# A change to a kernel

A Trainium2 kernel in Tile. Each change is traced through the code before it is run; then its result is given, and at the end why.

## The inputs

From the reference program:

~~~python
D_MODEL = 1024
BATCH = 1
SEQ = 512
DEPTH = 2
GRID_W = 64
CTX_LEN = 256
CONV_WIDTH = 512
CONV_K = 31
N_HEADS = 8
QK_DIM = 64
V_DIM = 2 * QK_DIM
ATTN_WIDTH = N_HEADS * V_DIM
QK_COLS = N_HEADS * 2 * QK_DIM
D_FF = 4 * D_MODEL
ROPE_BASE = 10000.0
N_FREQ_AXIS = QK_DIM // 4
Q_BLOCK = 128
EPS = 1e-6
CONV_OFF = 0
Q_OFF = CONV_OFF + 2 * CONV_WIDTH
K_OFF = Q_OFF + QK_COLS
V_OFF = K_OFF + QK_COLS
GATE_OFF = V_OFF + ATTN_WIDTH
IN_COLS = GATE_OFF + 2 * D_MODEL
kernel_name = "hybrid_conformer_diffattn_dit_block"
_drawn_inputs = setup_inputs
def setup_inputs(seed: int = 0) -> dict:
    key = jax.random.key(seed)
    ks = jax.random.split(key, 26)
    f = jnp.float32
    nrm = lambda k, shape, s: (jax.random.normal(k, shape, f) * s).astype(f)
    return {
        "x": nrm(ks[0], (BATCH, SEQ, D_MODEL), 1.0),
        "c": nrm(ks[1], (BATCH, D_MODEL), 1.0),
        "ctx": nrm(ks[2], (BATCH, CTX_LEN, D_MODEL), 1.0),
        "c_ctx": nrm(ks[3], (D_MODEL,), 1.0),
        "w_ada": nrm(ks[4], (DEPTH, D_MODEL, 6 * D_MODEL), 0.5 * D_MODEL ** -0.5),
        "b_ada": nrm(ks[5], (DEPTH, 6 * D_MODEL), 0.02),
        "norm1_g": 1.0 + nrm(ks[6], (DEPTH, D_MODEL), 0.02),
        "w_in": nrm(ks[7], (DEPTH, D_MODEL, IN_COLS), D_MODEL ** -0.5),
        "b_gate": nrm(ks[8], (DEPTH, 2 * D_MODEL), 0.02),
        "q_norm_g": 1.0 + nrm(ks[9], (DEPTH, QK_DIM), 0.02),
        "k_norm_g": 1.0 + nrm(ks[10], (DEPTH, QK_DIM), 0.02),
        "lam_q": nrm(ks[11], (DEPTH, 2, QK_DIM), 0.1),
        "lam_k": nrm(ks[12], (DEPTH, 2, QK_DIM), 0.1),
        "attn_norm_g": 1.0 + nrm(ks[13], (DEPTH, V_DIM), 0.02),
        "w_dw": nrm(ks[14], (DEPTH, CONV_K, CONV_WIDTH), CONV_K ** -0.5),
        "b_dw": nrm(ks[15], (DEPTH, CONV_WIDTH), 0.02),
        "conv_ln_g": 1.0 + nrm(ks[16], (DEPTH, CONV_WIDTH), 0.02),
        "conv_ln_b": nrm(ks[17], (DEPTH, CONV_WIDTH), 0.02),
        "w_conv_out": nrm(ks[18], (DEPTH, CONV_WIDTH, D_MODEL), CONV_WIDTH ** -0.5),
        "w_attn_out": nrm(ks[19], (DEPTH, ATTN_WIDTH, D_MODEL), ATTN_WIDTH ** -0.5),
        "w_out": nrm(ks[20], (DEPTH, D_MODEL, D_MODEL), D_MODEL ** -0.5),
        "norm2_g": 1.0 + nrm(ks[21], (DEPTH, D_MODEL), 0.02),
        "w_mlp1": nrm(ks[22], (DEPTH, D_MODEL, D_FF), D_MODEL ** -0.5),
        "w_mlp2": nrm(ks[23], (DEPTH, D_FF, D_MODEL), D_FF ** -0.5),
    }
def setup_inputs(seed=0):
    import zlib
    import numpy as np
    out = dict(_drawn_inputs(seed))
    spreads = {}
    factors = {'norm1_g': 8.0,
     'b_gate': 8.0,
     'q_norm_g': 8.0,
     'k_norm_g': 8.0,
     'lam_q': 6.775,
     'lam_k': 5.47,
     'attn_norm_g': 8.0,
     'b_dw': 8.0,
     'conv_ln_g': 8.0,
     'conv_ln_b': 8.0,
     'norm2_g': 4.277}
    for name, (base, spread) in spreads.items():
        noise = np.random.default_rng([zlib.crc32(name.encode()), seed]).standard_normal(out[name].shape)
        drawn = base * np.exp(spread * noise) if base else spread * noise
        out[name] = __import__('jax').numpy.asarray(drawn.astype(out[name].dtype))
    for name, factor in factors.items():
        out[name] = (out[name] * factor).astype(out[name].dtype)
    return out
~~~

## The kernel

This version passes the check below. Parts that the changes do not touch are left out, as marked.

~~~python
import math
from contextlib import ExitStack
import concourse.bass as bass
import concourse.tile as tile
from concourse import mybir
from concourse._compat import with_exitstack
F32 = mybir.dt.float32
F32R = mybir.dt.float32r
AF = mybir.ActivationFunctionType
ALU = mybir.AluOpType
AX = mybir.AxisListType
P = 128
D = 1024
KT = D // P
SEQ = 512
CTX = 256
NT = SEQ + CTX
NTT = NT // P
DEPTH = 2
H = 8
QK = 64
CW = 512
CT = CW // P
TAPS = 31
PAD = TAPS // 2
FF = 4096
EPS = 1e-6
Q_OFF = 2 * CW
K_OFF = Q_OFF + D
V_OFF = K_OFF + D
G_OFF = V_OFF + D
ZW = PAD + SEQ + PAD + CTX + PAD
ZC = PAD + SEQ + PAD
C_ID, C_ONE, C_COS, C_SIN, C_SGN, C_END = 0, 128, 256, 512, 768, 896
R_BADA, R_N1, R_N2, R_BG, R_BDW, R_LNG, R_LNB, R_ANG, R_C, R_CC, R_END = (
    0, 48, 56, 64, 80, 84, 88, 92, 93, 101, 109)
LAT = slice(0, SEQ)
CTXS = slice(SEQ, NT)
def f32(ap):
    return ap.bitcast(F32)
# ... lines 41 to 47 left out
):
    nc = tc.nc
    PSUM = bass.MemoryType.PSUM
    DRAM = bass.MemoryType.DRAM
    cpool = ctx.enter_context(tc.tile_pool(name="cpool", bufs=1))
    lpool = ctx.enter_context(tc.tile_pool(name="lpool", bufs=2))
    wpool = ctx.enter_context(tc.tile_pool(name="wpool", bufs=2))
    hpool = ctx.enter_context(tc.tile_pool(name="hpool", bufs=1))
    spool = ctx.enter_context(tc.tile_pool(name="spool", bufs=2))
    dpool = ctx.enter_context(tc.tile_pool(name="dpool", bufs=1, space=DRAM))
    psA = ctx.enter_context(tc.tile_pool(name="psA", bufs=2, space=PSUM))
    def mm_tile(name):
        return psA.tile([P, 512], F32, tag="mm", name=name)
    def split(hi, lo, src, lo_eng=None):
        nc.scalar.activation(out=hi, in_=src, func=AF.Copy)
        (lo_eng or nc.vector).tensor_tensor(out=lo, in0=src, in1=f32(hi), op=ALU.subtract)
    def raw_slab(src, name):
        r = state["tp"].tile([P, KT, 256], F32, tag="raw", name=name, bufs=state["nraw"])
        nc.sync.dma_start(r, src)
        return r
    def load_slab(src, name, shape=(KT, 256), lo_eng=None):
        r = state["tp"].tile([P, *shape], F32, tag="raw", name=f"r_{name}", bufs=state["nraw"])
        if isinstance(src, (list, tuple)):
            for dst, s in src:
                nc.sync.dma_start(r[:, :, dst], s)
        else:
            state["load"] = nc.sync.dma_start(r, src)
        hi = wpool.tile([P, *shape], F32R, tag="whi", name=f"h_{name}")
        lo = wpool.tile([P, *shape], F32R, tag="wlo", name=f"l_{name}")
# ... lines 77 to 80 left out
    def rows(src, col0, ncols):
        return src[:, col0 : col0 + ncols].rearrange("(k p) n -> p k n", p=P)
    def mm3(ps, st, mv, first, last):
        (sh, sl), (mh, ml) = st, mv
        nc.tensor.matmul(ps, sh, mh, start=first, stop=False)
        nc.tensor.matmul(ps, sh, ml, start=False, stop=False)
        nc.tensor.matmul(ps, sl, mh, start=False, stop=last)
    def fm_block(ps, w, m0, a, toks, nk=KT, lo_last=False):
        if lo_last:
# ... lines 90 to 100 left out
    cst = cpool.tile([P, C_END], F32, name="cst")
# ... lines 102 to 106 left out
    mhalf = cpool.tile([P, 8], F32, name="mhalf")
    nc.gpsimd.memset(mhalf, -0.5)
    xs_d = [dpool.tile([P, KT, NT], F32, name=f"xs_d{i}") for i in range(DEPTH)]
    at_d = [dpool.tile([H, P, NT], F32, name=f"at_d{i}") for i in range(DEPTH)]
    state = {}
    first = {}
    def qk_slab(i, h, lo_eng=None):
        return load_slab([(slice(0, P), rows(w_in[i], Q_OFF + h * P, P)),
                          (slice(P, 256), rows(w_in[i], K_OFF + h * P, P))], f"wqk{i}_{h}",
                         lo_eng=lo_eng)
    def v_slab(i, pr, lo_eng=None):
        return load_slab(rows(w_in[i], V_OFF + 256 * pr, 256), f"wv{i}_{pr}", lo_eng=lo_eng)
    def layer_params(i):
        L = {}
        mi = state["mi"]
        sm = state["tp"].tile([P, 512], F32, tag="t2k", bufs=3, name=f"sm{i}")
# ... lines 123 to 127 left out
        both = lpool.tile([P, 2, P], F32, tag="cols", name=f"cols{i}")
# ... lines 129 to 131 left out
        gr = lpool.tile([P, 2, QK], F32, tag="gr", name=f"gr{i}", bufs=1)
# ... lines 133 to 135 left out
        tC = lpool.tile([P, 4, 2, QK], F32, tag="tC", name=f"tC{i}", bufs=1)
        tS = lpool.tile([P, 4, 2, QK], F32, tag="tS", name=f"tS{i}", bufs=1)
# ... lines 138 to 149 left out
        lq = lpool.tile([2, QK], F32, tag="lq", name=f"lq{i}", bufs=1)
        lk = lpool.tile([2, QK], F32, tag="lk", name=f"lk{i}", bufs=1)
# ... lines 152 to 154 left out
        ls = lpool.tile([2, 1], F32, tag="ls", name=f"ls{i}", bufs=1)
# ... lines 156 to 159 left out
        nlam = lpool.tile([P, 1], F32, tag="nlam", name=f"nlam{i}")
        nc.vector.tensor_scalar(nlam, ps[:, 0:1], -lam_init, None, ALU.add)
        L["nlam"] = nlam
        ag = lpool.tile([P, 1], F32, tag="ag", name=f"ag{i}")
        nc.vector.tensor_scalar(ag, cols[:, R_ANG : R_ANG + 1], 1.0 - lam_init, None, ALU.mult)
        L["ag"] = ag
        L["ad"] = lpool.tile([P, 2, 48], F32, tag="ad", name=f"ad{i}")
        L["A1"] = lpool.tile([P, 2, KT], F32, tag="A1", name=f"A1{i}")
        L["A2"] = lpool.tile([P, 2, KT], F32, tag="A2", name=f"A2{i}")
        return L
    def ada_slab(i, L, s):
# ... lines 171 to 177 left out
        sb = state["tp"].tile([P, 512], F32, tag="t2k", bufs=3, name=f"adasb{i}_{s}")[:, :256]
# ... lines 179 to 192 left out
    def ada_gain(L, which, ks=slice(0, KT)):
        par, r0, nm = ((1, R_N1, "A1"), (4, R_N2, "A2"))[which]
        for s in range(2):
            nc.vector.scalar_tensor_tensor(
                out=L[nm][:, s, ks], in0=L["ad"][:, s, par * KT + ks.start : par * KT + ks.stop],
                scalar=1.0, in1=L["cols"][:, r0 + ks.start : r0 + ks.stop],
                op0=ALU.add, op1=ALU.mult)
    def rstd_bcast(colsum, n, scale, name, extra=None, eng=None):
        ms = spool.tile([P, 8], F32, tag="ms", name=f"ms_{name}")
# ... lines 202 to 208 left out
        dg = spool.tile([P, 4, P], F32, tag="dg", name=f"dg_{name}", bufs=1)
# ... lines 210 to 212 left out
    def bcast(ps, dg, n):
        nc.tensor.matmul(ps[:, : n * P], ones, dg[:, :n, :].rearrange("p t d -> p (t d)"),
                         start=True, stop=True)
    def norm_mod(xt, acc, toks, s, A, sh, hh, hl, name):
        mi = state["mi"]
        n = (toks.stop - toks.start) // P
        W = n * P
# ... lines 220 to 227 left out
        for k in range(KT):
            u = state["xp"].tile([P, 512], F32, tag="u", bufs=3, name=f"nu_{name}_{k}")
# ... lines 230 to 240 left out
    def sumsq(acc, xt, k, toks, name):
        if k == 0:
            nc.scalar.activation(out=acc[:, toks], in_=xt[:, k, toks], func=AF.Square)
        else:
            sq = state["xp"].tile([P, 512], F32, tag="u", bufs=3, name=f"nsq_{name}_{k}")
            W = toks.stop - toks.start
            nc.scalar.activation(out=sq[:, :W], in_=xt[:, k, toks], func=AF.Square)
            nc.vector.tensor_tensor(out=acc[:, toks], in0=acc[:, toks], in1=sq[:, :W], op=ALU.add)
    xpool = tc.tile_pool(name="xpool0", bufs=1, side="right", reuse_waits="tile")
    xp = xpool.__enter__()
    mpool = tc.tile_pool(name="mi0", bufs=2, space=PSUM)
    mp = mpool.__enter__()
    state["mi"] = lambda name: mp.tile([P, 512], F32, tag="mi", name=name)
    state["tp"], state["nraw"] = xp, 4
    XN = xp.tile([P, KT, NT], F32, tag="XN", name="XN0")
    X = xp.tile([P, KT, NT], F32, tag="X", name="X0")
    stp_ = tc.tile_pool(name="stage", bufs=4, reuse_waits="tile")
    stp = stp_.__enter__()
    xns = [stp.tile([P, D], F32, tag="xn", name=f"xn{t}", bufs=2) for t in range(NTT)]
    xrs = []
    for t in range(NTT):
        xr = stp.tile([P, D], F32, tag="xr", name=f"xr{t}", bufs=4)
        src = x[0, t * P : t * P + P, :] if t < 4 else ctx_in[0, (t - 4) * P : (t - 3) * P, :]
        nc.sync.dma_start(xr, src)
        xrs.append(xr)
        if t == 1:
            L = layer_params(0)
    w_qk = qk_slab(0, 0, nc.gpsimd)
    def flip(dst, src, t, name):
        for h in range(2):
            ps = mm_tile(f"{name}_{h}")
            for k in range(4):
                nc.tensor.transpose(ps[:, k * P : k * P + P],
                                    src[:, (4 * h + k) * P : (4 * h + k + 1) * P], ident)
            o = dst[:, 4 * h : 4 * h + 4, t * P : t * P + P]
            i_ = ps.rearrange("p (k d) -> p k d", k=4)
            if h == 0:
                nc.scalar.activation(out=o, in_=i_, func=AF.Copy)
            else:
                nc.vector.tensor_copy(o, i_)
    rs = spool.tile([P, 8], F32, tag="rs", name="rs", bufs=1)
# ... lines 282 to 290 left out
    cvec = cpool.tile([P, KT, 32], F32, name="cvec")
    nc.gpsimd.memset(cvec, 0.0)
    sg = spool.tile([P, 16], F32, tag="sg", name="sg", bufs=1)
# ... lines 294 to 298 left out
    hh = hpool.tile([P, KT, NT], F32R, tag="hh", name="h1h_0")
    hl = hpool.tile([P, KT, NT], F32R, tag="hl", name="h1l_0")
    ps_qk = [mm_tile(f"qk0_0_{t}") if t < 2 else
             mp.tile([P, 512], F32, tag="q0", name=f"qk0_0_{t}", bufs=4) for t in range(NTT)]
    def qk_part(k):
        for t in range(NTT):
            ts = slice(t * P, t * P + P)
            mm3(ps_qk[t][:, :256], (hh[:, k, ts], hl[:, k, ts]),
                (w_qk[0][:, k, :], w_qk[1][:, k, :]), k == 0, k == KT - 1)
# ... lines 308 to 328 left out
    def turn_tile(name):
        return mp.tile([P, 512], F32, tag="q0", name=name, bufs=4)
    for i in range(DEPTH):
        last = i == DEPTH - 1
        groups = [LAT] if last else [LAT, CTXS]
        halves = [slice(0, 256), slice(256, 512)] + ([] if last else [CTXS])
        qt_n = 4 if last else NTT
        nv = SEQ if last else NT
        cols = L["cols"]
        wi = w_in[i]
        qpool = tc.tile_pool(name=f"qpool{i}", bufs=2, side="right", reuse_waits="tile")
        qp = qpool.__enter__()
        apool = tc.tile_pool(name=f"apool{i}", bufs=2, reuse_waits="tile")
        ap = apool.__enter__()
        state["tp"], state["nraw"] = ap, 1
        def tp_tile(name):
            return pX.tile([P, 512], F32, tag="tp", name=name)
        def hst(k, t):
            s = slice(t * P, t * P + P)
            return hh[:, k, s], hl[:, k, s]
        zt = [None] * CT
        Z = None
        def conv_a(s):
            nonlocal Z
            if Z is None:
                Z = qp.tile([P, CT, ZW], F32, tag="qk", name=f"z{i}")
                for z0 in (0, PAD + SEQ, ZC + CTX):
                    nc.gpsimd.memset(Z[:, :, z0 : z0 + PAD], 0.0)
            w = load_slab(rows(wi, 256 * s, 256), f"wca{i}_{s}")
            for m in range(2):
                cc = 2 * s + m
                z = zt[cc] = Z[:, cc]
                for g in groups:
                    W = g.stop - g.start
                    ps = mm_tile(f"ca{i}_{cc}_{g.start}")
                    fm_block(ps[:, :W], w, m * P, lambda k: (hh[:, k], hl[:, k]), g)
                    z0 = PAD if g is LAT else ZC
                    nc.scalar.activation(out=z[:, z0 : z0 + W], in_=ps[:, :W], func=AF.Copy)
                    yield 5.3 if g is LAT else 2.7
        def conv_g(s):
            w = load_slab(rows(wi, CW + 256 * s, 256), f"wcg{i}_{s}")
            for m in range(2):
                cc = 2 * s + m
                for g in groups:
                    W = g.stop - g.start
                    ps = mm_tile(f"cg{i}_{cc}_{g.start}")
                    fm_block(ps[:, :W], w, m * P, lambda k: (hh[:, k], hl[:, k]), g)
                    z0 = PAD if g is LAT else ZC
                    sgt = ap.tile([P, 768], F32, tag="e0", name=f"sg{i}_{cc}_{g.start}", bufs=2)
                    nc.scalar.activation(out=sgt[:, :W], in_=ps[:, :W], func=AF.Sigmoid)
                    zz = zt[cc][:, z0 : z0 + W]
                    nc.vector.tensor_tensor(out=zz, in0=zz, in1=sgt[:, :W], op=ALU.mult)
                    yield 5.3 if g is LAT else 2.7
        wg = {}
        def gate_slab(half, s):
            wg[half, s] = load_slab(rows(wi, G_OFF + half * D + 256 * s, 256),
                                    f"wg{i}_{half}_{s}", lo_eng=nc.gpsimd)
        def conv_g1_ahead():
            g = conv_g(1)
            yield next(g)
            gate_slab(1, 0)
            yield from g
            gate_slab(1, 1)
        QKt, Vt = {}, {}
        hq = QK // 2
        def qk_head(h):
            pre = first.pop("ps") if h == 0 else []
            w = first.pop("w") if h == 0 else qk_slab(i, h)
            QA = qp.tile([P, 6, NT], F32R, tag="qk", name=f"qk{i}_{h}")
            QH, QL = QA[:, 0:4], QA[:, 4:6]
            R = ap.tile([P, NTT, 4], F32, tag="rqk", name=f"rqk{i}_{h}")
            QKt[h] = QH, QL, R
            def project(t):
                given = t < len(pre)
                ps = pre[t] if given else mm_tile(f"qk{i}_{h}_{t}")
                for k in range(0 if given else KT):
                    mm3(ps[:, :256], hst(k, t), (w[0][:, k], w[1][:, k]), k == 0, k == KT - 1)
                rw = ap.tile([P, 4, QK], F32, tag="rw", name=f"rw{i}_{h}_{t}", bufs=4)
                nc.scalar.activation(out=rw, in_=ps[:, :256].rearrange("p (g d) -> p g d", g=4),
                                     func=AF.Copy)
                sq = ap.tile([P, 4, QK], F32, tag="sc", name=f"sq{i}_{h}_{t}", bufs=4)
# ... lines 410 to 417 left out
                d = ap.tile([P, 4, 2, QK], F32, tag="dup", name=f"dup{i}_{h}_{t}", bufs=3)
                if t < 4:
                    a = ap.tile([P, 4, QK], F32, tag="sc", name=f"ra{i}_{h}_{t}", bufs=4)
                    b = ap.tile([P, 4, QK], F32, tag="sc", name=f"rb{i}_{h}_{t}", bufs=4)
                    v4 = rw.rearrange("p (s m) d -> p s m d", s=2)
                    bv = b.rearrange("p (s m) d -> p s m d", s=2)
                    nc.gpsimd.tensor_tensor(
                        out=a.rearrange("p (s m) d -> p s m d", s=2), in0=v4,
                        in1=L["tC"][:, t].unsqueeze(2).to_broadcast([P, 2, 2, QK]), op=ALU.mult)
                    for lo, o in ((0, hq), (hq, 0)):
                        nc.gpsimd.tensor_tensor(
                            out=bv[:, :, :, lo : lo + hq], in0=v4[:, :, :, o : o + hq],
                            in1=L["tS"][:, t, :, lo : lo + hq].unsqueeze(2)
                            .to_broadcast([P, 2, 2, hq]), op=ALU.mult)
                    nc.vector.tensor_tensor(
                        out=d, in0=a.unsqueeze(2).to_broadcast([P, 4, 2, QK]),
                        in1=b.unsqueeze(2).to_broadcast([P, 4, 2, QK]), op=ALU.add)
                else:
                    for s in range(2):
                        nc.gpsimd.tensor_tensor(
                            out=d[:, 2 * s : 2 * s + 2],
                            in0=rw[:, 2 * s : 2 * s + 2].unsqueeze(2).to_broadcast([P, 2, 2, QK]),
                            in1=L["gr"][:, s].unsqueeze(1).unsqueeze(1)
                            .to_broadcast([P, 2, 2, QK]), op=ALU.mult)
                return d
            def turn(t, d):
                nm = f"qkT{i}_{h}_{t}"
                tp = turn_tile(nm) if turn_tile else mm_tile(nm)
                for g in range(4):
                    nc.tensor.transpose(tp[:, g * P : g * P + P],
                                        d[:, g].rearrange("p a d -> p (a d)"), ident)
                tpv = tp.rearrange("p (g d) -> p g d", g=4)
                ts = slice(t * P, t * P + P)
                nc.scalar.activation(out=QH[:, :, ts], in_=tpv, func=AF.Copy)
                nc.vector.tensor_tensor(out=QL[:, :, ts], in0=tpv[:, 0:2],
                                        in1=f32(QH[:, 0:2, ts]), op=ALU.subtract)
                nc.vector.tensor_tensor(out=QH[QK:, 2:4, ts], in0=tpv[QK:, 2:4],
                                        in1=f32(QH[QK:, 2:4, ts]), op=ALU.subtract)
            def ctx_keys():
                ps = mm_tile(f"kc{i}_{h}")
                fm_block(ps[:, :CTX], w, P, lambda k: (hh[:, k], hl[:, k]), CTXS)
                kc = ap.tile([P, 4, QK], F32, tag="sc", name=f"kc{i}_{h}", bufs=4)
                kc = kc.rearrange("p g d -> p (g d)")
                nc.scalar.activation(out=kc, in_=ps[:, :CTX], func=AF.Copy)
                return kc
            def ctx_norm(kc):
                tp = mm_tile(f"kcT{i}_{h}")
                for j in range(2):
                    nc.tensor.transpose(tp[:, j * P : j * P + P], kc[:, j * P : j * P + P], ident)
                rw = ap.tile([P, 4, QK], F32, tag="rw", name=f"rwc{i}_{h}", bufs=4)
                nc.scalar.activation(out=rw, in_=tp[:, :256].rearrange("p (g d) -> p g d", g=4),
                                     func=AF.Copy)
                sq = ap.tile([P, 4, QK], F32, tag="sc", name=f"sqc{i}_{h}", bufs=4)
                nc.scalar.activation(out=sq, in_=rw, func=AF.Square)
                r = R[:, 4]
                nc.vector.tensor_reduce(out=r, in_=sq, axis=AX.X, op=ALU.add)
                nc.gpsimd.tensor_scalar(r, r, 64.0 * EPS, None, ALU.add)
                nc.gpsimd.tensor_tensor(out=r, in0=r, in1=mhalf[:, :4], op=ALU.pow)
                nc.vector.tensor_tensor(out=rw, in0=rw, in1=r.unsqueeze(2).to_broadcast([P, 4, QK]),
                                        op=ALU.mult)
                d = ap.tile([P, 4, 2, QK], F32, tag="dup", name=f"dupc{i}_{h}", bufs=3)
                nc.gpsimd.tensor_tensor(
                    out=d, in0=rw.unsqueeze(2).to_broadcast([P, 4, 2, QK]),
                    in1=L["gr"][:, 1].unsqueeze(1).unsqueeze(1).to_broadcast([P, 4, 2, QK]),
                    op=ALU.mult)
                return d
            def ctx_turn(d):
                tp = mm_tile(f"kcD{i}_{h}")
                for g in range(4):
                    nc.tensor.transpose(tp[:, g * P : g * P + P],
                                        d[:, g].rearrange("p a d -> p (a d)"), ident)
                tpv = tp.rearrange("p (j m d) -> p m j d", j=2, m=2)
                o = QH[:, 2:4, CTXS].rearrange("p m (j d) -> p m j d", j=2)
                nc.scalar.activation(out=o, in_=tpv, func=AF.Copy)
                nc.vector.tensor_tensor(out=o[QK:], in0=tpv[QK:], in1=f32(o[QK:]),
                                        op=ALU.subtract)
            done = []
            for t in range(qt_n):
                done.append((t, project(t)))
                yield 2.7
                if t >= 2:
                    turn(*done.pop(0))
                    yield 0.5
            if last:
                kc = ctx_keys()
                yield 2.7
                turn(*done.pop(0))
                yield 0.5
                d = ctx_norm(kc)
                yield 0.3
                late.append(lambda: turn(*done.pop(0)))
                late.append(lambda: ctx_turn(d))
            else:
                for _ in range(2):
                    late.append(lambda: turn(*done.pop(0)))
        late = []
        def with_late(gen):
            old, late[:] = list(late), []
            for c_ in gen:
                yield c_
                if old:
                    old.pop(0)()
                    yield 0.5
            for f_ in old:
                f_()
                yield 0.5
        def v_pair(pr):
            w = first.pop("v") if pr == 0 and "v" in first else v_slab(i, pr)
            vs = []
            for j in range(2):
                vs.append((ap.tile([P, NTT, P], F32R, tag="vh", name=f"vh{i}_{pr}_{j}", bufs=4),
                           ap.tile([P, NTT, P], F32R, tag="vl", name=f"vl{i}_{pr}_{j}", bufs=4)))
                Vt[2 * pr + j] = vs[j]
            for t in range(NTT):
                ps = mm_tile(f"v{i}_{pr}_{t}")
                for k in range(KT):
                    mm3(ps[:, :256], hst(k, t), (w[0][:, k, :], w[1][:, k, :]),
                        k == 0, k == KT - 1)
                for j in range(2):
                    split(vs[j][0][:, t, :], vs[j][1][:, t, :], ps[:, j * P : j * P + P])
                yield 2.7
        def attend(h):
            QH, QL, R = QKt[h]
            vh, vl = Vt[h]
            U = {}
            def scores(t):
                u, j = t // 2, t % 2
                lat = u < 2
                nk, kb = (NTT, 0) if lat else (2, 4)
                nkey = nk * P
                if j == 0:
                    ng = 2 if lat else 1
                    U[u] = dict(
                        nk=nk, kb=kb, gw=nk // ng,
                        wT=[[ap.tile([P, 3, 256], F32R, tag=tg, name=f"{tg}{i}_{h}_{u}_{g}",
                                     bufs=3) for tg in ("wth", "wtl")] for g in range(ng)],
                        es2=ap.tile([P, 2], F32, tag="es2", name=f"es2{i}_{h}_{u}"))
                nm = f"{i}_{h}_{t}"
                ts = slice(t * P, t * P + P)
                es = []
                st = ap.tile([P, 8], F32, tag="st", name=f"st{nm}", bufs=4)
                for m in range(2):
                    S = pS.tile([P, 768], F32, tag="S", name=f"S{nm}_{m}")
                    for lo, hi in ((0, 512), (512, 768)):
                        lo = max(lo, kb * P)
                        if hi <= lo:
                            continue
                        o = slice(lo - kb * P, hi - kb * P)
                        nc.tensor.matmul(S[:, o], QH[:, m, ts], QH[:, 2 + m, lo:hi],
                                         start=True, stop=False)
                        nc.tensor.matmul(S[:, o], QL[:, m, ts], QH[:, 2 + m, lo:hi],
                                         start=False, stop=True)
                    nc.vector.tensor_reduce(out=st[:, m : m + 1], in_=S[:, :nkey], axis=AX.X,
                                            op=ALU.max, negate=True)
                    nc.gpsimd.tensor_tensor(out=st[:, m : m + 1], in0=st[:, m : m + 1],
                                            in1=R[:, t, m : m + 1], op=ALU.mult)
                    e = ap.tile([P, 768], F32, tag=f"e{m}", name=f"e{m}{nm}", bufs=2 - m)
                    nc.scalar.activation(out=e[:, :nkey], in_=S[:, :nkey], func=AF.Exp,
                                         scale=R[:, t, m : m + 1], bias=st[:, m : m + 1],
                                         accum_out=st[:, 2 + m : 3 + m])
                    es.append(e)
                nc.vector.reciprocal(st[:, 4:5], st[:, 3:4])
                nc.vector.tensor_scalar(st[:, 5:6], st[:, 4:5], st[:, 2:3], L["nlam"],
                                        ALU.mult, ALU.mult)
                nc.gpsimd.tensor_tensor(out=st[:, 6:7], in0=st[:, 2:3], in1=st[:, 2:3],
                                        op=ALU.mult)
                nc.gpsimd.tensor_scalar(U[u]["es2"][:, j : j + 1], st[:, 6:7], EPS, None, ALU.mult)
                nc.vector.scalar_tensor_tensor(
                    out=es[0][:, :nkey], in0=es[1][:, :nkey], scalar=st[:, 5:6],
                    in1=es[0][:, :nkey], op0=ALU.mult, op1=ALU.add)
                W[t] = es[0]
            def turn(t):
                u, j = t // 2, t % 2
                wt, gw = W.pop(t), U[u]["gw"]
                js = slice(j * P, j * P + P)
                for g, (th, tl) in enumerate(U[u]["wT"]):
                    tp = tp_tile(f"wT{i}_{h}_{t}_{g}")
                    for q in range(gw):
                        kk = g * gw + q
                        nc.tensor.transpose(tp[:, q * P : q * P + P],
                                            wt[:, kk * P : kk * P + P], ident)
                    split(th[:, :gw, js], tl[:, :gw, js],
                          tp[:, : gw * P].rearrange("p (q d) -> p q d", q=gw))
            def values(u):
                d = U[u]
                nk, kb, gw = d["nk"], d["kb"], d["gw"]
                av = pX.tile([P, 512], F32, tag="av", name=f"av{i}_{h}_{u}")
                for kk in range(nk):
                    th, tl = d["wT"][kk // gw]
                    q = kk % gw
                    mm3(av[:, :256], (vh[:, kb + kk, :], vl[:, kb + kk, :]),
                        (th[:, q, :], tl[:, q, :]), kk == 0, kk == nk - 1)
                sq = ap.tile([P, 256], F32, tag="osq", name=f"osq{i}_{h}_{u}", bufs=1)
                nc.scalar.activation(out=sq, in_=av[:, :256], func=AF.Square)
                uo = ap.tile([P, 256], F32, tag="uo", name=f"uo{i}_{h}_{u}")
                nc.scalar.activation(out=uo, in_=av[:, :256], func=AF.Copy, scale=L["ag"])
                d["sq"], d["uo"], d["av"] = sq, uo, av
            def finish1(u):
                d = U[u]
                pc = d["av"][:, 256:258]
                for j in range(2):
                    nc.tensor.matmul(pc[:, j : j + 1], d["sq"][:, j * P : j * P + P],
                                     ones[:, 0:1], start=True, stop=True)
                d["dg"] = rstd_bcast(pc, 2, 1.0 / P, f"o{i}_{h}_{u}", extra=d["es2"],
                                     eng=nc.gpsimd)
            def finish2(u):
                d = U.pop(u)
                rb = d["av"]
                bcast(rb, d["dg"], 2)
                nc.vector.tensor_tensor(out=d["uo"], in0=d["uo"], in1=rb[:, :256], op=ALU.mult)
                nc.sync.dma_start(at_d[i][h, :, 256 * u : 256 * u + 256], d["uo"])
            W = {}
            nt = qt_n
            todo = []
            for t in range(nt):
                scores(t)
                yield 2.7 if t < 4 else 0.9
                todo.append((0.7 if t < 4 else 0.25, turn, t))
                if t % 2:
                    todo += [(2.0 if t < 4 else 0.7, values, t // 2), (0.45, finish1, t // 2),
                             (0.45, finish2, t // 2)]
                if t == 0:
                    continue
                for _ in range(2):
                    if len(todo) > 1:
                        c_, f_, a_ = todo.pop(0)
                        f_(a_)
                        yield c_
            carry.extend(todo)
        carry = []
        def drain(gen):
            for _ in gen:
                pass
        def chain_(*gens):
            for g in gens:
                yield from g
        def with_carry(gen):
            old, carry[:] = list(carry), []
            for n, cst_ in enumerate(gen):
                yield cst_
                for _ in range(2):
                    if old:
                        c_, f_, a_ = old.pop(0)
                        f_(a_)
                        yield c_
            for c_, f_, a_ in old:
                f_(a_)
                yield c_
        def rest_of(steps):
            for c_, f_, a_ in steps:
                f_(a_)
                yield c_ + 1.0
        def merge(main, fill, ratio):
            due = 0.0
            for cst_ in main:
                due += cst_ * ratio
                while fill is not None and due > 0:
                    try:
                        due -= next(fill)
                    except StopIteration:
                        fill = None
            if fill is not None:
                drain(fill)
        def part(gen, n):
            for _ in range(n):
                c_ = next(gen, None)
                if c_ is None:
                    return
                yield c_
        head0, v0 = qk_head(0), v_pair(0)
        if last:
            drain(part(head0, 2))
            drain(part(v0, 1))
            for _ in range(2):
                drain(part(head0, 1))
                drain(part(v0, 1))
                drain(part(head0, 1))
            drain(part(v0, 1))
            drain(part(head0, 2))
            drain(part(v0, 1))
            drain(part(head0, 1))
            drain(part(v0, 1))
        else:
            drain(part(head0, 2))
            drain(part(v0, 2))
            for _ in range(NTT - 2):
                drain(part(head0, 1))
                drain(part(v0, 1))
                drain(part(head0, 1))
        drain(head0)
        drain(v0)
        turn_tile = None
        for pl in early:
            pl.__exit__(None, None, None)
        pspool = tc.tile_pool(name=f"psS{i}", bufs=2, space=PSUM, reuse_waits="tile")
        pS = pspool.__enter__()
        psx = tc.tile_pool(name=f"psX{i}", bufs=1, space=PSUM, reuse_waits="tile")
        pX = psx.__enter__()
        att_cost = 18.6 if last else 23.5
        vgen = None
        for h in range(H):
            fill, fc = [], 0.0
            if h + 1 < H:
                qk = qk_head(h + 1)
                if h == 0 and late:
                    qk = with_late(qk)
                    drain(part(qk, 4))
                fill.append(qk)
                fc += 17.0
            rest, rc = iter(()), 2.0
            if h < 6:
                if h % 2 == 0:
                    vgen = v_pair(h // 2 + 1)
                rest = part(vgen, 3 if h % 2 == 0 else 4)
                rc = 8.1
            if h == H - 1:
                rest = chain_(conv_a(0), conv_a(1), conv_g(0), conv_g1_ahead())
                rc = 24.0 if last else 38.0
            fill.append(with_late(rest))
            fc += rc
            main = with_carry(attend(h))
            if h == H - 1:
                main = chain_(main, rest_of(carry))
            merge(main, chain_(*fill), fc / att_cost)
        for pl in (psx, pspool, apool):
            pl.__exit__(None, None, None)
        gpool = tc.tile_pool(name=f"gpool{i}", bufs=1, reuse_waits="tile")
        gp = gpool.__enter__()
        state["tp"], state["nraw"] = gp, 2
        mcp = tc.tile_pool(name=f"psC{i}", bufs=2, space=PSUM, reuse_waits="tile")
        mc = mcp.__enter__()
        mip = tc.tile_pool(name=f"psM{i}", bufs=4, space=PSUM, reuse_waits="tile")
        mi_ = mip.__enter__()
        state["mi"] = lambda name: mi_.tile([P, 512], F32, tag="mi", name=name)
        def ps_for(g, name):
            if g.start:
                return mc.tile([P, 512], F32, tag="mc", name=name)
            return mm_tile(name)
        def g3(name, dt=F32):
            return gp.tile([P, NT], dt, tag="g3", name=name, bufs=16)
        wdc = L["wdc"]
        CV = nv if last else SEQ + PAD + CTX
        CA = qp.tile([P, CT, SEQ + PAD + CTX], F32, tag="qk", name=f"cacc{i}")
        ca = [CA[:, cc] for cc in range(CT)]
        def taps():
            for cc in range(CT):
                for t in range(TAPS):
                    wcol = wdc[:, t * CT + cc : t * CT + cc + 1]
                    if t == 0:
                        nc.vector.tensor_scalar(ca[cc][:, :CV], zt[cc][:, 0:CV], wcol,
                                                cols[:, R_BDW + cc : R_BDW + cc + 1],
                                                ALU.mult, ALU.add)
                    else:
                        nc.vector.scalar_tensor_tensor(
                            out=ca[cc][:, :CV], in0=zt[cc][:, t : t + CV], scalar=wcol,
                            in1=ca[cc][:, :CV], op0=ALU.mult, op1=ALU.add)
                    yield
        tap = taps()
        def some_taps(n):
            for _ in range(n):
                next(tap, None)
        ga, gc = [None] * KT, [None] * KT
        for half, lst in ((1, ga), (0, gc)):
            for s in range(4):
                if (half, s) not in wg:
                    gate_slab(half, s)
                w = wg.pop((half, s))
                for m in range(2):
                    mb = 2 * s + m
                    t = g3(f"g{i}_{half}_{mb}")
                    lst[mb] = t
                    for g in groups:
                        W = g.stop - g.start
                        ps = ps_for(g, f"gt{i}_{half}_{mb}_{g.start}")
                        fm_block(ps[:, :W], w, m * P, lambda k: (hh[:, k], hl[:, k]), g)
                        bcol = R_BG + half * KT + mb
                        nc.scalar.activation(out=t[:, g], in_=ps[:, :W], func=AF.Sigmoid,
                                             bias=cols[:, bcol : bcol + 1])
                    some_taps(8)
                    if m == 0 and not state.get("ada_done"):
                        ada_slab(i, L, 8 + 4 * half + s)
        cgr = [(0, SEQ, 0)] + ([] if last else [(SEQ + PAD, CTX, SEQ)])
        CH = qp.tile([P, CT, NT], F32R, tag="qk", name=f"ch{i}")
        def layer_norm():
            bank, vs = {}, {}
            for a0, W, t0 in cgr:
                mu = bank[t0] = state["mi"](f"ln{i}_{t0}")
                for cc in range(CT):
                    nc.tensor.matmul(mu[:, :W], ones, ca[cc][:, a0 : a0 + W],
                                     start=cc == 0, stop=cc == CT - 1)
                v = vs[t0] = gp.tile([P, 512], F32, tag="t2k", bufs=3, name=f"vs{i}_{t0}")
                for cc in range(CT):
                    dd = ca[cc][:, a0 : a0 + W]
                    nc.vector.scalar_tensor_tensor(out=dd, in0=mu[:, :W], scalar=-1.0 / CW, in1=dd,
                                                   op0=ALU.mult, op1=ALU.add)
                    if cc == 0:
                        nc.scalar.activation(out=v[:, :W], in_=dd, func=AF.Square)
                    else:
                        sq = gp.tile([P, 512], F32, tag="ar", bufs=3, name=f"csq{i}_{t0}_{cc}")
                        nc.scalar.activation(out=sq[:, :W], in_=dd, func=AF.Square)
                        nc.vector.tensor_tensor(out=v[:, :W], in0=v[:, :W], in1=sq[:, :W],
                                                op=ALU.add)
            yield
            dg = {}
            for a0, W, t0 in cgr:
                n, pc = W // P, bank[t0]
                for t in range(n):
                    nc.tensor.matmul(pc[:, t : t + 1], vs[t0][:, t * P : t * P + P], ones[:, 0:1],
                                     start=True, stop=True)
                dg[t0] = rstd_bcast(pc[:, :n], n, 1.0 / CW, f"cv{i}_{t0}")
            yield
            for a0, W, t0 in cgr:
                rb = bank[t0]
                bcast(rb, dg[t0], W // P)
                for cc in range(CT):
                    dd = ca[cc][:, a0 : a0 + W]
                    g_c = cols[:, R_LNG + cc : R_LNG + cc + 1]
                    b_c = cols[:, R_LNB + cc : R_LNB + cc + 1]
                    nc.vector.scalar_tensor_tensor(out=dd, in0=dd, scalar=g_c, in1=rb[:, :W],
                                                   op0=ALU.mult, op1=ALU.mult)
                    sgt = gp.tile([P, 512], F32, tag="ar", bufs=3, name=f"cs{i}_{t0}_{cc}")
# ... lines 839 to 843 left out
        for g in groups:
            W = g.stop - g.start
            per = 512 // W
            for h in range(0, H, per):
                r = gp.tile([P, 512], F32, tag="t2k" if h // per % 2 else "ar", bufs=3,
# ... lines 849 to 851 left out
        for s in range(4):
# ... lines 853 to 855 left out
            for g in groups:
                W = g.stop - g.start
# ... lines 858 to 863 left out
            if s == 0:
                drain(tap)
                ln = layer_norm()
            next(ln, None)
        CL = hpool.tile([P, KT, NT], F32R, tag="hl", name=f"cl{i}")
        for cc in range(CT):
# ... lines 870 to 873 left out
        for s in range(2):
# ... lines 875 to 879 left out
            for m in range(4):
                mb = 4 * s + m
                for g in groups:
                    W = g.stop - g.start
# ... lines 884 to 889 left out
                for g in groups:
                    rr[g.start] = gp.tile([P, 512], F32, tag="ar", bufs=3,
# ... lines 892 to 904 left out
        xpool = tc.tile_pool(name=f"xpool{i + 1}", bufs=1, side="right", reuse_waits="tile")
        xp = xpool.__enter__()
        X = xp.tile([P, KT, NT], F32, tag="X", name=f"X{i + 1}")
        acc = xp.tile([P, NT], F32, tag="acc", name=f"acc{i}_2")
# ... lines 909 to 911 left out
        def residual(mb, g, ps, gate):
            W = g.stop - g.start
            s = int(g.start >= SEQ)
            nc.vector.scalar_tensor_tensor(
                out=X[:, mb, g], in0=ps[:, :W], scalar=gate[:, s, mb : mb + 1], in1=X[:, mb, g],
                op0=ALU.mult, op1=ALU.add)
        def out_block(w, s, g, m, hidden, gate, nm, stats):
            mb = 2 * s + m
            W = g.stop - g.start
            ps = ps_for(g, f"{nm}_{mb}_{g.start}")
            fm_block(ps[:, :W], w, m * P, hidden, g)
            residual(mb, g, ps, gate)
            if stats:
                sumsq(acc, X, mb, g, f"s{nm}_{g.start}")
# ... lines 926 to 946 left out
        h2h = hpool.tile([P, KT, NT], F32R, tag="hh", name=f"h2h{i}")
        h2l = hpool.tile([P, KT, NT], F32R, tag="hl", name=f"h2l{i}")
        def norm2(g):
            norm_mod(X, acc, g, int(g.start >= SEQ), L["A2"], sh2, h2h, h2l, f"n2_{i}_{g.start}")
        w1 = {}
        def mlp1_slab(cch, s):
            w1[cch, s] = load_slab(rows(w_mlp1[i], 1024 * cch + 256 * s, 256),
                                   f"w1_{i}_{cch}_{s}", lo_eng=nc.gpsimd if not last and cch + s < 2 else None)
        out_slabs(lambda s: load_slab(rows(w_out[i], 256 * s, 256), f"wo{i}_{s}"),
                  lambda k: (mh[k], ml[k]), gate1, f"o{i}", norm2, None,
                  (lambda: mlp1_slab(0, 0), lambda: mlp1_slab(0, 1)))
        if not last:
            Ln = layer_params(i + 1)
            acc = xp.tile([P, NT], F32, tag="acc", name=f"acc{i}_3")
            ada_todo = list(range(24))
            hh = hpool.tile([P, KT, NT], F32R, tag="hh", name=f"h1h_{i + 1}")
            hl = hpool.tile([P, KT, NT], F32R, tag="hl", name=f"h1l_{i + 1}")
        for cch in range(4):
            fh, fl = [None] * KT, [None] * KT
            def hidden(w, mb, m, g):
                W = g.stop - g.start
                ps = ps_for(g, f"f{i}_{cch}_{mb}_{g.start}")
                fm_block(ps[:, :W], w, m * P, lambda k: (h2h[:, k], h2l[:, k]), g)
                r = gp.tile([P, 512], F32, tag="ar", bufs=3, name=f"fr{i}_{cch}_{mb}_{g.start}")
                nc.scalar.activation(out=r[:, :W], in_=ps[:, :W], func=AF.Relu)
                nc.scalar.activation(out=fh[mb][:, g], in_=r[:, :W], func=AF.Square)
                nc.gpsimd.tensor_tensor(out=r[:, :W], in0=r[:, :W], in1=r[:, :W], op=ALU.mult)
                nc.vector.tensor_tensor(out=fl[mb][:, g], in0=r[:, :W], in1=f32(fh[mb][:, g]),
                                        op=ALU.subtract)
# ... lines 976 to 978 left out
            for s0 in ((0, 2), (2, 3), (3, 4)) if cch == 0 else ((n, n + 1) for n in range(4)):
                for s in range(*s0):
                    if (cch, s) not in w1:
                        mlp1_slab(cch, s)
                ws = {s: w1.pop((cch, s)) for s in range(*s0)}
                for g in halves if cch == 0 and s0[0] == 0 else groups:
                    for s in range(*s0):
                        for m in range(2):
                            hidden(ws[s], 2 * s + m, m, g)
                if not last and ada_todo:
                    for _ in range(*s0):
                        ada_slab(i + 1, Ln, ada_todo.pop(0))
            fin = cch == 3
            if fin and not last:
                ada_gain(Ln, 0)
            def norm1(g):
                if g is CTXS:
                    qk_start()
                norm_mod(X, acc, g, int(g.start >= SEQ), Ln["A1"], Ln["ad"][:, :, 0:KT], hh, hl,
                         f"n1_{i + 1}_{g.start}")
            def qk_start():
                w = first["w"]
                ps = first["ps"] = [(mm_tile if t < 2 else state["mi"])(f"qk{i + 1}_0_{t}")
                                    for t in range(4)]
                for k in range(KT):
                    for t in range(4):
                        ts = slice(t * P, t * P + P)
                        mm3(ps[t][:, :256], (hh[:, k, ts], hl[:, k, ts]),
                            (w[0][:, k, :], w[1][:, k, :]), k == 0, k == KT - 1)
            def after(s):
                if not last and ada_todo:
                    ada_slab(i + 1, Ln, ada_todo.pop(0))
                if fin and not last:
                    nc.sync.dma_start(xs_d[i + 1][:, 2 * s : 2 * s + 2, :],
                                      X[:, 2 * s : 2 * s + 2, :])
                if fin and last:
                    for t in range(4):
# ... lines 1016 to 1019 left out
                        ot = gp.tile([P, 512], F32, tag="t2k", bufs=3, name=f"ot{s}_{t}")
# ... lines 1021 to 1026 left out
            out_slabs(
# ... lines 1028 to 1030 left out
                lambda k: (fh[k], fl[k]), gate2, f"r{i}_{cch}",
                norm1 if fin and not last else None, after,
                (lambda: first.update(w=qk_slab(i + 1, 0, nc.gpsimd)),
                 lambda: first.update(v=v_slab(i + 1, 0, nc.gpsimd))) if fin and not last else ())
        if not last:
            while ada_todo:
                ada_slab(i + 1, Ln, ada_todo.pop(0))
            state["ada_done"] = True
            ada_gain(Ln, 1)
            L = Ln
# ... lines 1041 to 1045 left out
_INS = ['x', 'c', 'ctx', 'c_ctx', 'w_ada', 'b_ada', 'norm1_g', 'w_in', 'b_gate', 'q_norm_g',
        'k_norm_g', 'lam_q', 'lam_k', 'attn_norm_g', 'w_dw', 'b_dw', 'conv_ln_g', 'conv_ln_b',
        'w_conv_out', 'w_attn_out', 'w_out', 'norm2_g', 'w_mlp1', 'w_mlp2']
_OUTS = [((1, SEQ, D), 'float32')]
# ... lines 1050 to 1069 left out
def _small(g):
    import numpy as np
    a = np.zeros((DEPTH, P, 2, P), np.float32)
    for i in range(DEPTH):
        for r, v in ((R_BADA, g["b_ada"][i]), (R_N1, g["norm1_g"][i]), (R_N2, g["norm2_g"][i]),
                     (R_BG, g["b_gate"][i]), (R_BDW, g["b_dw"][i]), (R_LNG, g["conv_ln_g"][i]),
                     (R_LNB, g["conv_ln_b"][i]), (R_ANG, g["attn_norm_g"][i]),
                     (R_C, g["c"][0]), (R_CC, g["c_ctx"])):
            rows = v.reshape(-1, P)
            a[i, r : r + len(rows), 0] = rows
        a[i, : TAPS * CT, 1] = g["w_dw"][i].reshape(TAPS * CT, P)
    return a
def kernel(**inputs):
    import numpy as _np
    import concourse.bacc as _bacc
    import concourse.tile as _tile
    from concourse import mybir as _mybir
    from concourse.bass_utils import run_bass_kernel_spmd as _run
    nc = _bacc.Bacc("TRN2", target_bir_lowering=False, num_devices=1)
    arrays, args = {}, []
# ... lines 1090 to 1092 left out
    for name, a in given.items():
        arrays[f"in_{name}_dram"] = a
        args.append(nc.dram_tensor(f"in_{name}_dram", a.shape, _mybir.dt.from_np(a.dtype), kind="ExternalInput").ap())
    for i, (shape, dtype) in enumerate(_OUTS):
        dt = _mybir.dt.from_np(_np.dtype(dtype))
        args.append(nc.dram_tensor(f"out_{i}_dram", shape, dt, kind="ExternalOutput").ap())
# ... lines 1099 to 1104 left out
~~~

## The check

Each version is built for the chip and then run in the instruction-level simulator with its race detector on. The run must end, and the outputs must be finite and agree with the reference within bounds. A version can fail by a data race, a semaphore race, a deadlock, NaN or inf, wrong values, a read of memory that it has not written, or a refusal by the build. The simulator fills memory that was never written with NaN and refuses most reads of bytes that still belong to an earlier tile. Tile gives a tile its slot at its first write; tiles of one tag take their slots in the order in which the code first writes them, while other ready work may be reordered; a deadlock over slots is found when the kernel is built. The race detector takes semaphore waits and drains, with what follows from them, as order. Queue order serves between TensorE's matmuls and transposes, except in the row-tile case below; on another engine it does not order a compute instruction's write after an earlier compute instruction's read, whatever the distance. It also counts as data races, when nothing orders them, two engines on one PSUM bank and 32-partition quadrant, reads included; two matmuls from different row tiles of one tiling mode into one bank and quadrant; and two Pool instructions in which different Q7 cores both read or both write the same 16 partitions, the cores being counted from each operand's start partition. A wait on an engine's compute instruction covers its earlier compute instructions. Most reads of SBUF or PSUM bytes last written under another tensor's name are refused, padding included.

## Change 1, to the kernel above

~~~diff
--- before.py
+++ after.py
@@ -512,14 +512,24 @@
                     late.append(lambda: turn(*done.pop(0)))
         late = []
         def with_late(gen):
-            old, late[:] = list(late), []
             for c_ in gen:
                 yield c_
-                if old:
-                    old.pop(0)()
+                if late:
+                    late.pop(0)()
                     yield 0.5
-            for f_ in old:
-                f_()
+            while late:
+                late.pop(0)()
+                yield 0.5
+        def weave(a, b, every):
+            n = 0
+            for c_ in a:
+                yield c_
+                n += c_ > 2
+                if c_ > 2 and n % every == 0:
+                    yield next(b, 0.0)
+            yield from b
+            while late:
+                late.pop(0)()
                 yield 0.5
         def v_pair(pr):
             w = first.pop("v") if pr == 0 and "v" in first else v_slab(i, pr)
@@ -716,29 +726,28 @@
         att_cost = 18.6 if last else 23.5
         vgen = None
         for h in range(H):
-            fill, fc = [], 0.0
-            if h + 1 < H:
-                qk = qk_head(h + 1)
-                if h == 0 and late:
-                    qk = with_late(qk)
-                    drain(part(qk, 4))
-                fill.append(qk)
-                fc += 17.0
-            rest, rc = iter(()), 2.0
+            fc = 2.0
+            rest = iter(())
             if h < 6:
                 if h % 2 == 0:
                     vgen = v_pair(h // 2 + 1)
                 rest = part(vgen, 3 if h % 2 == 0 else 4)
-                rc = 8.1
+                fc = 8.1
             if h == H - 1:
                 rest = chain_(conv_a(0), conv_a(1), conv_g(0), conv_g1_ahead())
-                rc = 24.0 if last else 38.0
-            fill.append(with_late(rest))
-            fc += rc
+                fc = 24.0 if last else 38.0
+            rest = with_late(rest)
+            if h + 1 < H:
+                qk = qk_head(h + 1)
+                if h == 0:
+                    qk = with_late(qk)
+                    drain(part(qk, 4))
+                rest = weave(qk, rest, 2)
+                fc += 17.0
             main = with_carry(attend(h))
             if h == H - 1:
                 main = chain_(main, rest_of(carry))
-            merge(main, chain_(*fill), fc / att_cost)
+            merge(main, rest, fc / att_cost)
         for pl in (psx, pspool, apool):
             pl.__exit__(None, None, None)
         gpool = tc.tile_pool(name=f"gpool{i}", bufs=1, reuse_waits="tile")
~~~

### Trace

1. The hunks, in order.
   - `with_late`: the snapshot `old` goes, and entries are popped live from the shared list `late`. The tail becomes `while late`.
   - New `weave(a, b, every)`: Python control only. It mixes steps of `a` with steps of `b`, then flushes `late`.
   - Head loop: `fc` and `rc` are merged into `fc`. `rest` is wrapped by `with_late`, and for h < 7 it is woven with `qk_head(h + 1)`. This changes the order of the users of tags `mm`, `whi`, `wlo`, `raw`, `vh`, `vl`, `qk`, `rqk`, `dup`, `sc`, `rw`.
   - No instruction, shape, operand or tile size changes.

2. Is every late turn issued once, in order, before its reader? `qk_head` appends to `late` only at its end.
   - For h = 0, `late` holds head 0's two entries. `drain(part(qk, 4))` yields project 0 (2.7), a late turn (0.5), project 1 (2.7), a late turn (0.5). These are the same four steps as before.
   - At its end head 1 appends two entries, and `while late` of its own `with_late` runs them.
   - For h = 1 to 6 the raw `qk_head` appends at its end. Then `yield from b` pops some, or the closing `while late` in `weave` pops the rest. `merge` drains the fill before the next `attend`.
   - For h = 7 `late` is empty, because h = 6 flushed it.
   - Both consumers use `pop(0)`, and each lambda closes over its own head's `done` or `d`. In the last layer the order is turn of t = 3, then `ctx_turn(d)`. QH is complete before `attend(h + 1)`.

3. Can `b` steal an entry too early? `late` is empty between the drain and the end of the projections, so `weave`'s `next(b, 0.0)` finds nothing to pop while a `done` list is still filling. An exhausted `b` gives 0.0, which `merge` subtracts harmlessly.

4. Are the V tiles complete before `attend` reads them? `v_pair` has 6 yields. `part(vgen, 3)` at even h and `part(vgen, 4)` at odd h cover them, and both are fully drained. For h = 0 and 1, heads 2 and 3 are ready before `attend(2)`. At h = 6 and 7 no V work is due.

5. Weight slabs: `whi` and `wlo` have 2 slots, and `raw` has one. In first-write order the slabs are q1, v1, q2, q3, v2, q4, q5, v3, q6, q7.
   - At h = 0, q1 and v1 are live, and head 0's and v0's slabs are finished.
   - At h = 1, v1 and q2 are live, and q1 ended inside h = 0.
   - At h = 2, q3 and v2 are live, and v1 and q2 are finished.
   - Never more than two are live. A `raw` tile is read only while its own slab is split. The body of `load_slab` is partly left out, but its raw use does not depend on the weave. Conv at h = 7 starts after q7's projections.

6. `vh` and `vl` have 4 slots. v_pair(2) at h = 2 writes heads 4 and 5 into the slots of heads 0 and 1. Could it now start before head 1's last reads?
   - In layer 0 (nt = 6), `attend(1)` leaves the carry T4, T5, V2, F1, F2.
   - The ratio is 25.1 / 23.5 = 1.068. S0 gives due 2.88; P0 and P1 take it to -2.52. T4 and T5 bring it to about -1.98. S1 brings it to about 0.90.
   - `weave` resumes with n = 2 and calls `next(b)`. The first v_pair(2) step is therefore traced before `values(2)` of head 1, which still reads `vh[:, kb + kk, :]` of head 1.
   - This is a real inversion: head 5's first write waits for a release by an instruction written later.

7. Does that inversion form a cycle? The waiting splits hold one `mm` bank.
   - `values(2)` needs `wT` from T4 and T5, written earlier. It needs an `av` bank, whose earlier user has passed `finish2`, and head 1's V, already written. It uses no `mm` bank, no slab and nothing of `qk_head`.
   - T4 and T5 need `tp`, `wth` and `wtl`. The next `wth` users belong to head 2's T0, which is later in the carry order.
   - Later `mm` users may be left with the other bank, but `values(2)` does not depend on them. With other ready work reordered, the values run, the slot frees and the splits follow.

8. Is such an inversion something the slot rule can carry? `e0` has 2 slots. After `attend(1)`, e0 of t = 4 and t = 5 wait for T4 and T5, yet `with_carry` traces S0 of head 2, a third `e0` writer, before T4. That structure is untouched, and its wait is resolved by the same reordering. The `e0` wait and the new `vh` wait end at T4 and `values(2)` respectively. T4 depends on neither new writer, and `values(2)` depends on T4 and T5 and not on S0, so the two waits do not close on each other.

9. The same count at h = 4 gives heads 6 and 7 over heads 2 and 3: `attend(3)` leaves the same carry, and the argument of step 7 holds. In the last layer the carry is T3, V1, F1, F2 and the ratio is 1.35. V1 is traced before due turns positive, so no inversion arises. At h = 0 v_pair(1) takes the two pairs of slots that v_pair(0) left unused.

10. Other shared tags.
    - `dup` (3 slots): around head 0's late turns at most three tiles are live, as in the old four-step drain. For later heads `late` is flushed before the next head.
    - `qk` (2): QA(h + 1) needs QA(h - 1), whose last readers are the scores of `attend(h - 1)`, all traced earlier. The carry reads no Q or K.
    - `rqk` (2): R is read only in scores, so the same holds.
    - `mm`: each bank is filled and evacuated inside one step, so there is no hold across a weave yield.

11. Accumulation and banks. Each v or qk step writes a whole start-to-stop group into its own bank before it yields, so weaving cannot put two open groups into one bank. The Trainium skill's PSUM page warns that a second `first_mm` in one bank and quadrant clears the first group's bits; that needs a shared bank, and live tiles never share one.

12. Races. No hand-written waits exist here. Data edges and slot releases come from the same tile accesses, whose set is unchanged. New Pool neighbours would be `qk_head`'s rotary products beside attention's small ones, already mixed by `merge`. The `lo` part of `v_pair`'s default slab split is on the Vector engine unless the left-out lines say otherwise.

13. Weighing: the riskiest new access is v_pair(2)'s write of head 5's `vh` and `vl` before head 1's last `values` in layer 0. It closes because `values` uses `pX.tile(..., tag="av")` and inputs all written earlier, so it never waits on the blocked splits. The remaining risk is a slot deadlock in the build, should the scheduler handle this inversion worse than the `e0` one. The forecast is a pass.

Verdict before the run: it passes the check (chance of passing: 86 in 100).

### Result

The version passed the check.

## Why change 1 passed

A near version read memory that it had not written, or went out of bounds:

~~~text
RuntimeError: Attempt to read data for sbuf tensor qk0_7_5127 (id: 566) accessed memory that's potentially conflicting with
  - qk0_5_3759 (line 397, id: 411)
~~~

From that version to this one:

~~~diff
--- before.py
+++ after.py
@@ -529,4 +529,7 @@
                     yield next(b, 0.0)
             yield from b
+            while late:
+                late.pop(0)()
+                yield 0.5
         def v_pair(pr):
             w = first.pop("v") if pr == 0 and "v" in first else v_slab(i, pr)
~~~

The weakest place is head 7's last two turns in layer 0. `qk_head` leaves them in `late`, and all must be traced before `attend(7)`, whose first scores read `QH[:, 2 + m, lo:hi]` over all 768 key columns.

At h = 6 there is no V work, so `b` is `with_late(iter(()))`. `weave` calls `yield next(b, 0.0)` after the second projection. `late` is still empty then, so `b` ends at once. When `qk_head(7)` later appends its turns for t = 4 and 5, `yield from b` yields nothing. Only the closing `while late:` in `weave` issues them, and `merge` drains the fill before the next head.

The near version lacks exactly those three lines. Columns 512 to 767 of head 7's tile stay unwritten when the scores read them. `tag="qk"` has two slots, so they still hold head 5's bytes. The message names `qk0_7_5127` against `qk0_5_3759`. The exact reading instruction is not printed; the score matmul is likely.

Heads 2 to 6 did not depend on the tail. In layer 0 three `next` calls meet three V steps, so `b` is paused, not ended, and `yield from b` reaches its own flush. The deciding rule, no read of bytes of an earlier tile, comes from the check and the message.

On a chip. No chip run of this version is shown, and a pass in the simulator leaves that open.

The trace in hindsight. The forecast was right. Step 2 decided it: "the closing `while late` in `weave` pops the rest", with `late` empty at h = 7 "because h = 6 flushed it". It did not say why h = 6 is special: `b` has already ended there.

Recounted: the carry T4, T5, V2, F1, F2; ratio 1.068; due 2.88, -2.52, about -1.98, about 0.90; last-layer ratio 1.35. All hold. One sentence of step 10 is too wide: "R is read only in scores". `ctx_norm` also reads `r = R[:, 4]`, inside its own head's `qk_head` steps. Those reads are traced before that head's scores, so the conclusion for `rqk` stands. 

The pass settles the doubt of steps 6 to 9: the build accepts the `vh` inversion against head 1's `values(2)`. Step 5 rested partly on the left-out body of `load_slab`, and step 12 on its default split engine.

To carry over. When generators that flush a shared list are interleaved, check the trip whose filler is empty: it may end before the producer appends, so a flush must follow the producer before the first reader.
